# A change to a kernel

A Trainium2 kernel in raw Bass. Each change is traced through the code before it is run; then its result is given, and at the end why.

## The inputs

From the reference program:

~~~python
D_MODEL = 1024
BATCH = 1
SEQ = 1024
DEPTH = 1
CHUNK = 64
Q_BLOCK = 128
EPS = 1e-6
POOL_WIDTH = D_MODEL // 4
POOL_WINDOWS = (2, 4, 8, 16)
POOL_GROUPS = len(POOL_WINDOWS)
POOL_GROUP = POOL_WIDTH // POOL_GROUPS
GLA_WIDTH = D_MODEL // 4
GLA_HEADS = 4
GLA_HEAD_DIM = GLA_WIDTH // GLA_HEADS
GLA_GATE_RANK = 16
GLA_TAU = 16.0
FOX_WIDTH = D_MODEL - POOL_WIDTH - GLA_WIDTH
FOX_HEAD_DIM = 64
FOX_HEADS = FOX_WIDTH // FOX_HEAD_DIM
D_FF = ((-(-8 * D_MODEL // 3)) + 255) // 256 * 256
IN_SIZES = (POOL_WIDTH,
            GLA_WIDTH, GLA_WIDTH, GLA_WIDTH, GLA_WIDTH,
            GLA_GATE_RANK,
            FOX_WIDTH, FOX_WIDTH, FOX_WIDTH,
            FOX_HEADS)
IN_WIDTH = sum(IN_SIZES)
CTX_LEN = 256
GRID_W = 64
N_MIXERS = 3
N_ATTN = (DEPTH + 2) // N_MIXERS
N_FNET = (DEPTH + 1) // N_MIXERS
N_RWKV = DEPTH // N_MIXERS
NORM_EPS = 1e-6
DA_HEADS = 8
DA_HEAD_DIM = D_MODEL // DA_HEADS // 2
ROPE_BASE = 10000.0
SUBLN_EPS = 1e-5
FN_GROUPS = 8
def setup_inputs(seed=0):
    out = dict(first_inputs(seed))
    for name, value in second_inputs(seed + 1).items():
        if name != "x":
            out[name + "_2"] = value
    return out
def setup_inputs(seed=0):
    import zlib
    import numpy as np
    out = dict(_drawn_inputs(seed))
    spreads = {}
    factors = {'ln1': 3.414,
     'b_a': 3.943,
     'gla_gn': 8.0,
     'ln2': 4.226,
     'ln_f': 2.736,
     'ctx_2': 4.021,
     'c_ctx_2': 2.996,
     'norm_gain_2': 8.0,
     'ada_b_2': 3.912,
     'final_gain_2': 7.858,
     'da_lam_q_2': 8.0,
     'da_lam_k_2': 8.0,
     'da_subln_gain_2': 22.206}
    for name, (base, spread) in spreads.items():
        noise = np.random.default_rng([zlib.crc32(name.encode()), seed]).standard_normal(out[name].shape)
        drawn = base * np.exp(spread * noise) if base else spread * noise
        out[name] = jnp.asarray(drawn.astype(out[name].dtype))
    for name, factor in factors.items():
        out[name] = (out[name] * factor).astype(out[name].dtype)
    return out
~~~

## The kernel

This version passes the check below. Parts that the changes do not touch are left out, as marked.

~~~python
import math
from collections import namedtuple
from contextlib import ExitStack
import numpy as np
import concourse.bass as bass
from concourse import mybir
F32 = mybir.dt.float32
F32R = mybir.dt.float32r
U32 = mybir.dt.uint32
ACT = mybir.ActivationFunctionType
ALU = mybir.AluOpType
AX = mybir.AxisListType
P = 128
D = 1024
KT = D // P
# ... lines 16 to 65 left out
        self.psum = ctx.enter_context(nc.psum_tensor("psum", [P, 8 * 512], F32))
# ... lines 67 to 78 left out
        self.core, self.name, self.stack = core, name, ExitStack()
# ... lines 80 to 89 left out
    def __init__(self, ph, core, bufs, last, pieces, raws=2):
# ... lines 91 to 93 left out
        self.core, self.bufs, self.last, self.pieces = core, bufs, last, pieces
# ... lines 95 to 117 left out
        before = [x for x in range(c) if self.bufs[x] == b]
# ... lines 119 to 190 left out
    def __init__(self, ph, core, y, hi, lo, groups, width, gain, bias=None, first_bank=0, slots=None, tmp=None):
        self.core, self.y, self.hi_t, self.lo_t = core, y, hi, lo
        self.groups, self.width, self.gain, self.bias = groups, width, gain, bias
        self.bank, self.slots = (lambda n: core.ps[first_bank + n % 4]), slots or groups * width
# ... lines 195 to 238 left out
        self.core = core
# ... lines 240 to 245 left out
    def pair(self, i, c, first=False):
        b, use = ((0, i * 2 + 4), (1, i + 5), (0, i * 2 + 5))[c]
# ... lines 248 to 257 left out
        b, use, free = tile
# ... lines 259 to 262 left out
        b, use, _ = tile
# ... lines 264 to 266 left out
        b, use, _ = tile
# ... lines 268 to 271 left out
        b, use, _ = tile
# ... lines 273 to 282 left out
def mixers(core, mix, mix_at, gates):
# ... lines 284 to 294 left out
    with Phase(core, "fox") as ph, Phase(core, "gla") as pg, Phase(core, "gate") as pa, Phase(core, "in") as pi:
# ... lines 296 to 316 left out
        kc = pa.sb("kc", [P, 34], F32)
# ... lines 318 to 371 left out
        s = {n: ph.sem(n) for n in names.split()}
# ... lines 373 to 387 left out
        with nc.Block() as block:
            @block.sync
            def _(sync):
# ... lines 391 to 399 left out
                sync.dma_start(kc[:, :], d["shape_consts"][:, K_INVC:K_INVC + 34]).then_inc(s_pool_c, 16)
# ... lines 401 to 419 left out
            def _(pool):
# ... lines 421 to 436 left out
                def pooled(c):
                    src, dst = pool_bufs[1], pool_bufs[0]
                    pool.tensor_tensor(dst[:, 0:16], src[:, 0:16], kc[:, 16 * c:16 * c + 16], ALU.mult)
                    step(pool.tensor_scalar(dst[:, 16:SEQ], src[:, 16:SEQ], kc[:, 32 + c:33 + c], 1.0, ALU.mult, ALU.mult))
# ... lines 441 to 1156 left out
        self.core, self.feat, self.w_src, self.raw, self.wh, self.wl = core, feat, w_src, raw, wh, wl
# ... lines 1158 to 1233 left out
        self.core, self.rows, self.hi_t, self.lo_t, self.tmp, self.gain, self.bias = core, rows, hi, lo, tmp, gain, bias
# ... lines 1235 to 1272 left out
SecondHalf = namedtuple("SecondHalf", "sync pool act dve pe turn add scaled squares means roots inverse normalised whole "
                        "s_t s_add s_ss s_x s_x3 s_st3 s_hc s_gate_st mm wlo ahi alo raw_at hc x3_row row_loaded s_x1")
def second_half(core, ph, pg, pd, mix, mix_at, hid, hid_at):
# ... lines 1276 to 1317 left out
    s_cx, s_css, s_cms, s_crt, s_crec, s_cy, s_ct, s_chi, s_ctmp, s_clo, s_hc_st, s_hc = (
# ... lines 1319 to 1325 left out
    s_row, s_add, s_ss2, s_ms2, s_rt2, s_rec, s_mean = (
# ... lines 1327 to 1335 left out
    nothing = lambda _: None
    def rounds(eng, g, body, stages=()):
        first = len(stages) if g else 1
# ... lines 1339 to 1454 left out
    def squares(act, t, j):
        act.wait_ge(s_t if j else s_add, t + 1)
# ... lines 1457 to 1530 left out
    def add(dve, t):
# ... lines 1532 to 1534 left out
        dve.tensor_tensor(rows(t), core.psum[:, (t % 4) * 1024:(t % 4 + 1) * 1024], rows(t), ALU.add).then_inc(s_add, 1)
# ... lines 1536 to 1672 left out
    def pe_program(pe):
        ws.start_pieces(pe)
        op.pe_first(pe)
        first, second = range(0, 4), range(4, KT)
# ... lines 1677 to 1729 left out
        for g in range(2):
            def body(i, first, last):
                if g and last:
                    for t in range(4):
                        if t == 3:
                            pe.wait_ge(s_add, 6)
# ... lines 1736 to 1744 left out
                for b in range(2):
# ... lines 1746 to 1748 left out
                    for t in (0, 2, 3, 1) if first and b == 0 and g == 0 else range(4):
                        if g == 0 and first and b == 0 and t < 2:
                            pe.wait_ge(s_prod if t else s_silu, 2 * FT + 2)
                        if g and first and b == 0:
                            pe.wait_ge(s_add, t + 1)
# ... lines 1754 to 1756 left out
    return SecondHalf(sync_program, pool_program, act_program, dve_program, pe_program, turn, add, scaled, squares, means,
                      roots, inverse, normalised, whole, s_t, s_add, s_ss2, s_x, s_x3, s_st3, s_hc, s_gate_st, mm, wlo, ahi, alo,
# ... lines 1759 to 1785 left out
class HeadWeights:
    BUF = {"q": 0, "k": 1, "z": 0, "v": 1}
    SOURCE = {"q": 0, "k": 1, "v": 2, "z": 3}
    PIECES, FIRST = 10, 3
    def __init__(self, ph, core):
        self.core = core
# ... lines 1792 to 1797 left out
    def done(self, h, p):
        return h * self.PIECES + self.FIRST + p + 1
# ... lines 1800 to 1822 left out
        rh, rl = hi[:, k, at:at + n], lo[:, k, at:at + n]
        pe.matmul(out, wh, rh, start=(k == 0), stop=False)
        pe.matmul(out, wh, rl, start=False, stop=False)
        last = pe.matmul(out, wl, rh, start=False, stop=(k == KT - 1))
        if k == KT - 1:
            last.then_inc(self.piece_done, 1)
def differential_attention(core, ph, mix_at, lead):
    nc, d, ps, hc = core.nc, core.d, core.ps, lead.hc
    STEPS = 2 * NKT
    TILE = "qqkkkzz"
    FROM = (0, 1, 1, 0, 2, 0, 1)
    BANK = (1, 2, 1, 2, 1, 6, 7)
    V_FROM, V_BANK = (2, 0, 1), (6, 7, 6)
    CONTEXT = 2
    TURN_BANK, O_BANK, SS_BANK, VT_BANK = (7, 6, 5), (0, 3), (4, 7), (4, 2, 6)
    TURNS = len(TURN_BANK)
    VT = ((0, 4), (4, 4), (8, 2))
    def spread(units, slots):
        share, spent, out = sum(u[2] for u in units) / slots, 0.0, [[] for _ in range(slots)]
        for p, k, c in units:
            out[min(int(spent / share), slots - 1)].append((p, k))
            spent += c
        return out
    SHARING = 15
    before, *chunks = spread([(p, k, 0.5 if FROM[p] == CONTEXT else 1.0) for p in range(5) for k in range(KT)], SHARING + 1)
    chunks += [[] for _ in range(STEPS - SHARING)]
    end = [max(n for n in range(STEPS) if (p, KT - 1) in chunks[n]) for p in range(5)]
    z_and_v = spread([(p, k, 0.5 if p == 7 else 0.75 if p == 5 else 1.0) for p in range(5, 10) for k in range(KT)], 16)
    z_alone = spread([(p, k, 1.0) for p in range(5, 7) for k in range(KT)], 10) + [[] for _ in range(6)]
    ended = lambda slots: {n: p for n in range(16) for p, k in slots[n] if k == KT - 1}
    KB = 1024
    place = lambda name, shape, at, dt=F32: nc.alloc_sbuf_tensor_at(f"diff_{name}", shape, dt, offset=mix_at + at * KB)
    if True:
        pr = place("probs", [P, 8, NKEY], 0)
        pt = [place(n, [P, 2, HALF], at, F32R) for n, at in (("pt_hi", 40), ("pt_lo", 44))]
        vT = place("v_features", [P, NKEY], 64)
        qk = FullScores(NKEY, place)
        v = [place(n, [P, NKT, P], at, F32R) for n, at in (("v_hi", 95), ("v_lo", 100))]
        rope = place("rope_half", [P, 2, HALF], 105)
        rc = place("rope_cos", [P, HALF], 109)
        rsn = place("rope_sin", [P, HALF], 111)
        p1 = place("probs_1", [P, NKEY], 113)
        third = place("pt_third", [P, 2, HALF], 113, F32R)
        zs = place("silu_z", [P, SEQ], 118)
        ob = place("o", [P, HALF], 122)
        rt = ph.sb("rstd", [P, HALF], F32)
        ones = ph.sb("ones", [P, P], F32)
        nm = ph.sb("neg_max", [P, 2, 2], F32)
        rs = ph.sb("row_sum", [P, 2, 2], F32)
        rr = ph.sb("recip", [P, 2, 2], F32)
        nl = ph.sb("neg_lam_ratio", [P, 2], F32)
        first_hi, first_lo = ({c: place(f"first_{c}_{n}", [P, D], 16 + 8 * m + 4 * j, F32R) for m, c in enumerate("kz")}
                              for j, n in enumerate(("hi", "lo")))
        first_raw = {c: place(f"first_{c}_whole", [P, D], 16 + 8 * m + 4) for m, c in enumerate("kz")}
        ws = HeadWeights(ph, core)
        OUT_AT = {1: 48, 2: 56, 3: 105, 4: 69, 5: 77, 6: 85}
        LAST = HEADS2 - 1
        OUT_STEPS = {0: (0, 0), 3: (0, 1), 6: (0, 2), 9: (0, 3), 11: (0, 4), 12: (0, 5), 14: (0, 6), 15: (1, 0), 16: (1, 1),
                     17: (1, 2), 18: (1, 3)}
        ROW_STEPS, REST_STEPS = {3: 4, 6: 5, 9: 6, 14: 7}, {5: 4, 8: 5, 11: 6}
        FEATURE_STEPS = {0: 2, 2: 3, 4: 4, 7: 5, 9: 6}
        out_hi, out_lo, out_raw = {}, {}, {}
        for k, b in ((0, 1), (7, 0)):
            out_hi[k], out_lo[k], out_raw[k] = core.wh[:, b, :], core.wl[:, b, :], core.wraw[:, b, :]
        for k, at in OUT_AT.items():
            out_hi[k] = place(f"out_w{k}_hi", [P, D], at, F32R)[:, :]
            out_lo[k] = place(f"out_w{k}_lo", [P, D], at + 4, F32R)[:, :]
            out_raw[k] = place(f"out_w{k}_whole", [P, D], at + 4)[:, :]
        feat_raw = nc.alloc_sbuf_tensor_at("out_feat_whole", [P, KT, SEQ], F32, offset=core.hl_at)
        y = place("out_rows", [P, NT, D], 0)
        x3 = place("out_x", [P, 2, D], 32)
        fg = place("out_final_gain", [P, D], 40)
        gt = place("out_gt_row", [P, D], 64)
        out_sq = place("out_sq", [P, D], 118)
        oss = ph.sb("out_ss", [P, NT + 1], F32)
        OUT_BANKS = ((1, 1), (0, 4), (5, 1), (3, 4))
        out_w_loaded = lambda k: (lead.row_loaded[k], 32)
        feature_loaded = lambda k: (lead.s_x1[k], 32)
        x3_loaded = lambda t: (lead.s_x[t % 2], 16 * (NT // 2 + t // 2 + 1))
        so = {n: ph.sem(f"out_{n}") for n in ("w_hi_act w_hi_dve w_lo feat_hi feat_lo_pool feat_lo_dve mm read summed squares "
# ... lines 1903 to 1909 stand in the diff
        FIRST_VT_BANK = (6, 2, 6)
        FIRST_ROPE = {"q0": 16, "k0": 16, "k1": 32, "q1": 32}
        def first_bank(name):
            c, part, bank = FIRST[name]
            if part != CONTEXT:
                return ps[bank][:, :]
            return ps[bank][:, 0:CTX]
        names = ("rope cos_term shuffled sin_term rotated qk_hi qk_done v_copied z_copied z_done v_turned v_hi v_done "
                 "score0 score1 max0 max1 prob0 prob1 rsum nl comb scaled pt_turned pt_hi pt_lo pv_done o_copied ss_done ln "
                 "rstd o_step o_ready o_stored")
        s = {n: ph.sem(n) for n in names.split()}
        swap = [(j + 16) % 32 for j in range(32)]
        turned_hi = lambda n: pt[0][:, n % TURNS, :] if n % TURNS < 2 else third[:, 0, :]
        turned_lo = lambda n: pt[1][:, n % TURNS, :] if n % TURNS < 2 else third[:, 1, :]
        def heads(eng, scores, values, next_v=lambda h: None):
            scores(0, False, True)
            with eng.Fori(0, HEADS2 - 2) as i:
                values(i, True)
                next_v(i + 2)
                scores(i + 1, True, True)
            values(HEADS2 - 2, True)
            scores(HEADS2 - 1, True, False)
            values(HEADS2 - 1, False)
        with nc.Block() as block:
            @block.sync
            def _(sync):
                lead.sync(sync)
                sync.sem_inc(s["o_stored"], 16)
                def load(h, c, before):
                    ws.load(sync, h, c, d["da_w_in"][4 * h + ws.SOURCE[c], :, :], before)
                def load_rope(half):
                    sync.dma_start(rope[:, :, :], d["rope"][:, :, half * HALF:(half + 1) * HALF]).then_inc(s["rope"], 16)
                def second_rope(h):
                    sync.wait_ge(s["cos_term"], 4 * h + 1)
                    sync.wait_ge(s["sin_term"], 4 * h + 1)
                    load_rope(1)
                def first_rope(h):
                    sync.wait_ge(s["cos_term"], 4 * h + 3)
                    sync.wait_ge(s["sin_term"], 4 * h + 3)
                    load_rope(0)
                def store(h, g):
                    sync.wait_ge(s["o_ready"], 2 * h + g + 3)
                    sync.dma_start(d["o_feat"][h, :, g * HALF:(g + 1) * HALF], rt[:, :]).then_inc(s["o_stored"], 16)
                def scores(h, tail, more):
                    if tail:
                        store(h - 1, 1)
                    if more:
                        load(h + 1, "q", ws.done(h, 6))
                        load(h + 1, "k", ws.v_done(h + 1, 2))
                def values(h):
                    second_rope(h + 1)
                    load(h + 1, "z", ws.done(h + 1, 1))
                    first_rope(h + 1)
                    store(h, 0)
                def load_out_w(k):
                    sync.dma_start(out_raw[k], d["da_w_out"][k, :, :]).then_inc(out_w_loaded(k)[0], 16)
                def load_feature(k):
                    sync.dma_start(feat_raw[:, k, :], d["o_feat"][k, :, :]).then_inc(feature_loaded(k)[0], 16)
                def next_v(h):
                    load(h, "v", ws.done(h - 1, 4))
                sync.wait_ge(lead.s_st3, 64)
                for j in range(2):
                    kept = d["o_feat"][4 + 2 * j:6 + 2 * j, :, :].rearrange("t p n -> p t n")
                    sync.dma_start(hc[j][:, :, :].bitcast(F32).rearrange("p k n -> p (k n)").rearrange("p (t n) -> p t n", t=2),
                                   kept).then_inc(lead.s_hc, 16)
                sync.wait_ge(lead.mm, 2 * FT - 1)
                load(0, "q", None)
                sync.wait_ge(lead.mm, 2 * FT)
                load(0, "v", None)
                sync.wait_ge(lead.wlo, 2 * FT + 2)
                for c in "kz":
                    sync.dma_start(first_raw[c][:, :], d["da_w_in"][ws.SOURCE[c], :, :]).then_inc(s_first_loaded[c], 16)
                load_rope(0)
                for t in range(4, 8):
                    sync.wait_ge(lead.s_x3, t + 1)
                    sync.dma_start(d["x3"][t, :, :], lead.x3_row(t)).then_inc(lead.s_st3, 16)
                sync.wait_ge(s["cos_term"], 2)
                sync.wait_ge(s["sin_term"], 2)
                load_rope(1)
                sync.wait_ge(s["cos_term"], 4)
# ... lines 1990 to 2029 left out
            def _(pool):
                def sine_term(h, j):
                    pool.wait_ge(s["shuffled"], 4 * h + j + 1)
# ... lines 2033 to 2095 left out
            def _(act):
# ... lines 2097 to 2113 left out
                def v_copy(h, j, again=True):
                    n, at = CTX if V_FROM[j] == CONTEXT else HALF, V_FROM[j] * HALF
# ... lines 2116 to 2118 left out
                    act.activation(vT[:, at:at + n], ps[V_BANK[j]][:, 0:n], ACT.Copy).then_inc(s["v_copied"], 1)
# ... lines 2120 to 2207 left out
                        if slot in (12, 14) and not more:
                            feature_hi(slot // 2 - 6)
                def out_w_hi(k):
                    act.wait_ge(*out_w_loaded(k))
                    act.activation(out_hi[k], out_raw[k], ACT.Copy).then_inc(so["w_hi_act"], 1)
                def feature_hi(k):
                    act.wait_ge(*feature_loaded(k))
                    act.activation(core.hh[:, k, :], feat_raw[:, k, :], ACT.Copy).then_inc(so["feat_hi"], 1)
                def last_feature_hi(g):
                    act.wait_ge(s["o_ready"], 2 * LAST + g + 3)
                    act.activation(core.hh[:, LAST, g * HALF:(g + 1) * HALF], rt[:, :], ACT.Copy).then_inc(so["feat_hi"], 1)
                def values(h, more):
                    hi(h, 0)
                    hi(h, 1)
                    for n in range(STEPS):
                        if n + 2 < STEPS:
                            hi(h, n + 2)
                        if not more and n in FEATURE_STEPS:
                            feature_hi(FEATURE_STEPS[n])
                        if not more and n == 15:
                            last_feature_hi(0)
                        if more:
                            next_head(h + 1, n)
                        if n in (3, 5):
                            silu_z(h, (n - 3) // 2)
                        if n == 10:
                            output(h, 0)
                            square(h, 0)
                        if n == 12:
                            rstd(h, 0)
                def next_v(h):
                    ws.round_hi(act, h, "v")
                def sums(t, j, n):
                    lead.squares(act, t, j)
                    act.wait_ge(lead.s_ss, 8 + n)
                def first_v(name):
                    part = FIRST[name][1]
                    n, at = CTX if part == CONTEXT else HALF, part * HALF
                    act.wait_ge(ws.piece_done, first_done[name])
                    act.activation(vT[:, at:at + n], first_bank(name), ACT.Copy).then_inc(s["v_copied"], 1)
                def first_split(name):
                    c, part, _ = FIRST[name]
                    if part == CONTEXT:
                        act.wait_ge(ws.piece_done, first_done[name])
                    else:
                        act.wait_ge(s["rotated"], ROTATED.index(name) + 1)
                    for z in range(2):
                        if c == "q":
                            last = qk.round_q(act, rc, z, part * HALF, HALF, DH ** -0.5)
                        elif part == CONTEXT:
                            last = qk.round_k(act, first_bank(name), z, SEQ, CTX)
                        else:
                            last = qk.round_k(act, rc, z, part * HALF, HALF)
                        last.then_inc(s["qk_hi"], 1)
                def first_round(c):
                    b = ws.BUF[c]
                    act.wait_ge(s_first_loaded[c], 16)
                    act.activation(first_hi[c][:, :], first_raw[c][:, :], ACT.Copy).then_inc(s_first_hi[c], 1)
                    act.wait_ge(ws.loaded[b], 16)
                    act.sem_inc(ws.loaded[b], 16)
                    act.wait_ge(ws.hi[b], 1)
                    act.sem_inc(ws.hi[b], 1)
                rows = lead.turn
                ws.round_hi(act, 0, "q")
                sums(4, 0, 1)
                ws.round_hi(act, 0, "v")
                sums(5, 0, 2)
                sums(4, 1, 3)
                for k in range(3):
                    rows.act(act, 0, k)
                first_round("k")
                sums(6, 0, 4)
                rows.act(act, 0, 3)
                sums(5, 1, 5)
                rows.act(act, 0, 4)
                sums(7, 0, 6)
                rows.act(act, 0, 5)
                sums(6, 1, 7)
                rows.act(act, 0, 6)
                sums(7, 1, 8)
# ... lines 2288 to 2300 stand in the diff
                first_split("k1")
                for j in range(3):
                    v_hi(0, j, FIRST_VT_BANK)
                heads(act, scores, values, next_v)
                output(LAST, 1)
                square(LAST, 1, kept=True)
                rstd(LAST, 1)
                last_feature_hi(1)
                def out_squares(t, o, n):
                    act.wait_ge(so["summed"], n + 1)
                    act.activation(out_sq[:, o], y[:, t, o], ACT.Square, accum_out=oss[:, n:n + 1]).then_inc(so["squares"], 1)
                def out_root(t):
                    act.wait_ge(so["means"], t + 1)
                    act.activation(oss[:, t:t + 1], oss[:, t:t + 1], ACT.Sqrt).then_inc(so["roots"], 1)
                for t in range(NT - 1):
                    out_squares(t, slice(0, D), t)
                    out_root(t)
                out_squares(NT - 1, slice(0, HALF), NT - 1)
                out_squares(NT - 1, slice(HALF, D), NT)
                out_root(NT)
            @block.vector
            def _(dve):
                lead.dve(dve)
                dve.sem_inc(s["comb"], 1)
                dve.sem_inc(s["pt_lo"], TURNS)
                dve.sem_inc(s["o_step"], 1)
                dve.sem_inc(s["o_ready"], 2)
                dve.memset(ones[:, :], 1.0)
                def terms(h, j):
                    dve.wait_ge(s["rope"], 32 * h + (16, 32, 32, 48)[j])
                    dve.wait_ge(ws.piece_done, ws.done(h, j))
                    if j:
                        dve.wait_ge(s["qk_done"], 10 * h + 2 * j)
                    dve.tensor_tensor(rc[:, :], ps[BANK[j]][:, :], rope[:, 0, :], ALU.mult).then_inc(s["cos_term"], 1)
                    dve.stream_shuffle(rsn[:, :], ps[BANK[j]][:, :], swap).then_inc(s["shuffled"], 1)
                def rotated(h, j):
                    dve.wait_ge(s["cos_term"], 4 * h + j + 1)
                    dve.wait_ge(s["sin_term"], 4 * h + j + 1)
                    dve.tensor_tensor(rc[:, :], rc[:, :], rsn[:, :], ALU.add).then_inc(s["rotated"], 1)
                def qk_lo(h, j, z):
                    dve.wait_ge(s["qk_hi"], 10 * h + 2 * j + z + 1)
                    if j < 2:
                        last = qk.rest_q(dve, rc, z, FROM[j] * HALF, HALF, DH ** -0.5)
                    elif j < 4:
                        last = qk.rest_k(dve, rc, z, FROM[j] * HALF, HALF)
                    else:
                        last = qk.rest_k(dve, ps[BANK[4]], z, SEQ, CTX)
                    last.then_inc(s["qk_done"], 1)
                def v_lo(h, j, banks=VT_BANK):
                    at, n = VT[j]
                    dve.wait_ge(s["v_hi"], 3 * h + j + 1)
                    dve.tensor_tensor(v[1][:, at:at + n, :], ps[banks[j]][:, 0:n * P].rearrange("p (t m) -> p t m", t=n),
                                      v[0][:, at:at + n, :].bitcast(F32), ALU.subtract).then_inc(s["v_done"], 1)
                def maxes(h, qb, z):
                    dve.wait_ge(s[f"score{z}"], h * 8 + qb + 1)
                    dve.tensor_reduce(nm[:, qb % 2, z:z + 1], core.psum[:, 1536 * z:1536 * z + NKEY], AX.X, ALU.max,
                                      negate=True).then_inc(s[f"max{z}"], 1)
                def ratios(h, qb):
                    u = h * 8 + qb
                    b = qb % 2
                    dve.wait_ge(s["prob0"], u + 2)
                    dve.wait_ge(s["prob1"], u + 2)
                    dve.wait_ge(s["scaled"], u + 1)
                    dve.reciprocal(rr[:, b, :], rs[:, b, :]).then_inc(s["rsum"], 1)
                    dve.wait_ge(s["rsum"], u + 1)
                    dve.scalar_tensor_tensor(nl[:, b:b + 1], rr[:, b, 1:2], core.neglam[:, 0:1], rs[:, b, 0:1],
                                             ALU.mult, ALU.mult).then_inc(s["nl"], 1)
                def combine(h, qb):
                    u = h * 8 + qb
                    dve.wait_ge(s["nl"], u + 1)
                    dve.scalar_tensor_tensor(pr[:, qb, :], p1[:, :], nl[:, qb % 2:qb % 2 + 1], pr[:, qb, :],
                                             ALU.mult, ALU.add).then_inc(s["comb"], 1)
                def lo(h, n):
                    dve.wait_ge(s["pt_hi"], STEPS * h + n + 1)
                    dve.tensor_tensor(turned_lo(n), ps[TURN_BANK[n % TURNS]][:, :], turned_hi(n).bitcast(F32),
                                      ALU.subtract).then_inc(s["pt_lo"], 1)
                def gated(h, g):
                    c = 2 * h + g
                    dve.wait_ge(s["rstd"], c + 1)
                    dve.wait_ge(s["z_done"], 2 * h + 2)
# ... lines 2381 to 2442 left out
                def first_terms(name):
# ... lines 2444 to 2449 left out
                    dve.stream_shuffle(rsn[:, :], first_bank(name), swap).then_inc(s["shuffled"], 1)
                def first_rest(name):
                    c, part, _ = FIRST[name]
                    for z in range(2):
# ... lines 2454 to 2456 left out
                        elif part == CONTEXT:
# ... lines 2458 to 2479 left out
                first_terms("q0")
# ... lines 2481 to 2486 left out
                first_rest("q0")
                for k in range(5, KT):
                    rows.dve(dve, 1, k)
                first_terms("k0")
                rotated(0, 1)
                first_rest("k0")
                first_rest("kc")
# ... lines 2494 to 2548 left out
            def _(pe):
# ... lines 2550 to 2552 left out
                def contract(h, p, k, early=False):
                    c, ctx = TILE[p], FROM[p] == CONTEXT
                    if k == 0:
# ... lines 2556 to 2561 left out
                        elif p < 5:
                            pe.wait_ge(s["shuffled"], 4 * h + p - 1)
                        elif p == 5:
                            pe.wait_ge(s["v_done"], 3 * h + 3)
                        else:
                            pe.wait_ge(s["ln"], 2 * h + 1)
                            pe.wait_ge(s["shuffled"], 4 * h + 4)
# ... lines 2569 to 2571 left out
                def contract_v(h, j, k):
                    ctx = V_FROM[j] == CONTEXT
                    if k == 0:
                        if j == 0:
                            ws.wait_tile(pe, h, "v")
                        if j == 2:
                            pe.wait_ge(s["v_copied"], 3 * h + 1)
# ... lines 2579 to 2583 left out
                def turn_v(h, j, banks=VT_BANK):
                    at, n = VT[j]
                    pe.wait_ge(s["v_copied"], 3 * h + 3)
# ... lines 2587 to 2604 left out
                def turn(h, n, more):
# ... lines 2606 to 2608 left out
                    if n == 0 and more:
                        pe.wait_ge(s["v_copied"], 3 * h + 6)
# ... lines 2611 to 2633 left out
                def scores(h, tail, more):
                    for slot in range(16):
                        score(h, slot // 2, slot % 2, not tail)
                        if slot == 0 and tail:
                            squares(h - 1, 1)
                        for p, k in (z_and_v if more else z_alone)[slot]:
                            if p < 7:
                                contract(h, p, k, not tail)
                            else:
                                contract_v(h + 1, p - 7, k)
                def out_wait(t, k):
                    pe.wait_ge(so["w_lo"], k + 1)
                    if k < POOL_FEATURES:
                        pe.wait_ge(so["feat_lo_pool"], k + 1)
                    else:
                        pe.wait_ge(so["feat_lo_dve"], k - POOL_FEATURES + 1 + (k == LAST and t >= 4))
                    if k == 0 and t == 0:
                        pe.wait_ge(s["prob0"], 8 * HEADS2 + 1)
                    if k == 0 and t == 1:
                        pe.wait_ge(s["o_copied"], 4 * LAST + 3)
                        pe.wait_ge(s["ln"], 2 * LAST + 2)
                    if k == 0 and t == 2:
                        pe.wait_ge(s["pt_lo"], STEPS * HEADS2 + TURNS)
                    if k == 0 and t == 3:
                        pe.wait_ge(s["o_copied"], 4 * LAST + 5)
                        pe.wait_ge(s["ln"], 2 * LAST + 3)
                    if k == 0 and t >= 4:
                        pe.wait_ge(so["read"], t - 3)
                def out_products(t, k, cs=range(2)):
                    bank, step = OUT_BANKS[t % 4]
                    o = slice(t * P, (t + 1) * P)
                    for f, w, m in ((core.hh, out_hi, 0), (core.hh, out_lo, 1), (core.hl, out_hi, 2)):
                        for c in cs:
                            last = pe.matmul(ps[bank + c * step][:, :], f[:, k, o], w[k][:, c * HALF:(c + 1) * HALF],
                                             start=(k == 0 and m == 0), stop=(k == KT - 1 and m == 2))
                    if k == KT - 1:
                        last.then_inc(so["mm"], 1)
                def out_unit(t, k):
                    out_wait(t, k)
                    out_products(t, k)
                def values(h, more):
                    if more:
                        for p, k in before:
                            contract(h + 1, p, k)
                    turn(h, 0, more)
                    turn(h, 1, more)
                    for n in range(STEPS):
                        if n + 2 < STEPS:
                            turn(h, n + 2, more)
                        if n:
                            times_v(h, n)
                        if more:
                            for p, k in chunks[n]:
                                contract(h + 1, p, k)
                            if n in (16, 17):
                                if n == 16:
                                    pe.wait_ge(s["ln"], 2 * h + 2)
                                else:
                                    pe.wait_ge(s["shuffled"], 4 * h + 8)
                                turn_v(h + 1, n - 16)
                        if not more and n in OUT_STEPS:
                            out_unit(*OUT_STEPS[n])
                        if n == 0:
                            times_v(h, 0)
                        if n == 11:
                            squares(h, 0)
                    if more:
                        turn_v(h + 1, 2)
                def first(name, ks=range(KT), split=False):
                    c, part, _ = FIRST[name]
                    hi, lo = (hc[0], hc[1]) if part == CONTEXT else (core.hh, core.hl)
                    n, at = (CTX, 0) if part == CONTEXT else (HALF, part * HALF)
                    for k in ks:
                        if split:
                            pe.wait_ge(rows.lo, part * KT + k + 1)
                        own = (first_hi[c], first_lo[c]) if c == "k" else None
                        ws.contract(pe, c, first_bank(name), hi, lo, at, n, k, own)
                rows = lead.turn
                pe.wait_ge(lead.s_add, 7)
                ws.wait_tile(pe, 0, "q")
# ... lines 2714 to 2738 stand in the diff
                first("q1", range(0, 4))
                pe.wait_ge(s["shuffled"], 2)
                turn_v(0, 0, FIRST_VT_BANK)
                turn_v(0, 1, FIRST_VT_BANK)
                first("q1", range(4, KT))
                pe.wait_ge(s["v_done"], 1)
                turn_v(0, 2, FIRST_VT_BANK)
                heads(pe, scores, values)
                out_unit(1, 4)
                squares(LAST, 1)
                out_unit(0, 7)
                for k in range(5, KT):
                    out_unit(1, k)
                for t in range(2, NT - 1):
                    for k in range(KT):
                        out_unit(t, k)
                for k in range(KT):
                    out_wait(NT - 1, k)
                for c in range(2):
                    for k in range(KT):
                        out_products(NT - 1, k, (c,))
def program(nc, d):
    with ExitStack() as ctx:
        core = Core(nc, ctx, d)
        with ExitStack() as first:
            mix_at = next_place(nc)
            mix = first.enter_context(nc.sbuf_tensor("mix", [P, KT, SEQ], F32))
            with ExitStack() as rows:
                gate_rows = rows.enter_context(nc.sbuf_tensor("gate_rows", [P, SEQ], F32))
                mixers(core, mix, mix_at, gate_rows)
            core.clear_semaphores()
            hid_at = next_place(nc)
            hid = first.enter_context(nc.sbuf_tensor("hid", [P, FT, SEQ], F32))
            with Phase(core, "wo") as po, Phase(core, "gu") as pg, Phase(core, "down") as pd, Phase(core, "diff") as ph:
                lead = second_half(core, po, pg, pd, mix, mix_at, hid, hid_at)
                differential_attention(core, ph, mix_at, lead)
def feature_tiles(w):
    k, n = w.shape[0] // P, w.shape[1] // P
    return np.ascontiguousarray(w.reshape(k, P, n, P).transpose(2, 1, 0, 3).reshape(n, P, k * P))
def column(v):
    return v.reshape(-1, P).T
def shape_constants():
    c = np.zeros((P, NK), np.float32)
    p = np.arange(P)
    c[:, K_ID:K_ID + P] = np.eye(P)
    c[:, K_BLK:K_BLK + P] = p[:, None] // DH == p[None, :] // DH
    c[:, K_NEG:K_NEG + P] = np.where(p[None, :] > p[:, None], np.float32(NEG), 0)
    for t in range(2):
        window = np.where(p < 64, (2, 8)[t], (4, 16)[t])
        c[:, K_INVC + 16 * t:K_INVC + 16 * t + 16] = 1.0 / np.minimum(np.arange(1, 17)[None, :], window[:, None])
        c[:, K_INVW + t] = 1.0 / window
    c[:, K_SEL:K_SEL + 8] = p[:, None] % 32 == np.arange(8)[None, :]
    same = (p[:, None] // CHUNK == p[None, :] // CHUNK) & (p[:, None] <= p[None, :])
    mask = np.tile(same.astype(np.uint32), (1, 4))
    n = np.arange(SEQ)
    inv = (np.float32(10000.0) ** (-np.arange(0, 32, 2, dtype=np.float32) / np.float32(32))).astype(np.float32)
    pos = np.stack([n // 64, n % 64]).astype(np.float32)
    ang = (pos[(p % 64) // 32][:, :] * inv[p % 16][:, None]).astype(np.float32)
    sign = np.where((p % 32) < 16, -1.0, 1.0).astype(np.float32)[:, None]
    rope = np.ascontiguousarray(np.stack([np.cos(ang), sign * np.sin(ang)], axis=1).astype(np.float32))
    return c, mask, rope
def layout(i):
    f = lambda n: np.asarray(i[n])
    a = {}
    w = f("w_in")[0]
    pad = lambda *blocks: np.concatenate(blocks, axis=1)
    zeros = lambda n: np.zeros((D, n), w.dtype)
    pool, gq, gk, gv, gg, ga, fq, fk, fv, ff = np.split(w, np.cumsum([256, 256, 256, 256, 256, 16, 512, 512, 512]), axis=1)
    tile = lambda m, j: m[:, j * P:(j + 1) * P]
    order = [pad(ga, zeros(16), ff, zeros(88)), pool]
    for j in range(2):
        order += [tile(m, j) for m in (gq, gk, gv, gg)]
    for j in range(4):
        order += [tile(m, j) for m in (fq, fk, fv)]
    a["w_in"] = feature_tiles(np.concatenate(order, axis=1))
    wp = np.zeros((P, 2, P), w.dtype)
    for g in range(4):
        r = slice((g % 2) * 64, (g % 2 + 1) * 64)
        wp[r, g // 2, r] = f("w_pool")[0, g]
    a["w_pool"] = wp
# ... lines 2819 to 2825 left out
    da = np.split(f("da_w_in_2")[0], 4, axis=1)
# ... lines 2827 to 2854 left out
~~~

## The check

Each version is built for the chip and then run in the instruction-level simulator with its race detector on. The run must end, and the outputs must be finite and agree with the reference within bounds. A version can fail by a data race, a semaphore race, a deadlock, NaN or inf, wrong values, a read of memory that it has not written, or a refusal by the build. The simulator fills memory that was never written with NaN and refuses most reads of bytes that still belong to an earlier tile. The race detector takes semaphore waits and drains, with what follows from them, as order. Queue order serves between TensorE's matmuls and transposes, except in the row-tile case below; on another engine it does not order a compute instruction's write after an earlier compute instruction's read, whatever the distance. It also counts as data races, when nothing orders them, two engines on one PSUM bank and 32-partition quadrant, reads included; two matmuls from different row tiles of one tiling mode into one bank and quadrant; and two Pool instructions in which different Q7 cores both read or both write the same 16 partitions, the cores being counted from each operand's start partition. A wait on an engine's compute instruction covers its earlier compute instructions. Most reads of SBUF or PSUM bytes last written under another tensor's name are refused, padding included.

## Change 1, to the kernel above

~~~diff
--- before.py
+++ after.py
@@ -1903,7 +1903,7 @@
                                               "means roots inverse y_ready stored row gain").split()}
         ACT_ROWS, POOL_FEATURES = 4, 4
         s_first_loaded, s_first_hi, s_first_lo = ({c: ph.sem(f"first_{c}_{n}") for c in "kz"} for n in ("loaded", "hi", "lo"))
-        FIRST = {"q0": ("q", 0, 4), "v0": ("v", 0, 5), "k0": ("k", 0, 6), "vc": ("v", CONTEXT, 7), "kc": ("k", CONTEXT, 4),
+        FIRST = {"vc": ("v", CONTEXT, 7), "q0": ("q", 0, 4), "v0": ("v", 0, 5), "k0": ("k", 0, 6), "kc": ("k", CONTEXT, 4),
                  "k1": ("k", 1, 5), "v1": ("v", 1, 0), "q1": ("q", 1, 7)}
         first_done = {name: n + 1 for n, name in enumerate(FIRST)}
         ROTATED, SPLIT = ("q0", "k0", "k1", "q1"), ("q0", "k0", "kc", "k1", "q1")
@@ -2288,13 +2288,13 @@
                 rows.act(act, 0, 7)
                 lead.roots(act, 1)
                 first_round("z")
+                first_v("vc")
                 first_v("v0")
                 for k in range(4):
                     rows.act(act, 1, k)
                 first_split("q0")
                 for k in range(4, KT):
                     rows.act(act, 1, k)
-                first_v("vc")
                 for name in ("k0", "kc"):
                     first_split(name)
                 first_v("v1")
@@ -2714,25 +2714,27 @@
                 for k in range(4):
                     rows.pe(pe, 0, 4 + k)
                     first("q0", (k,), split=True)
-                first("q0", range(4, KT), split=True)
                 ws.wait_tile(pe, 0, "v")
+                pe.wait_ge(lead.s_hc, 32)
+                pe.wait_ge(lead.s_add, 8)
+                for k in range(4, KT):
+                    first("vc", range(2 * k - 8, 2 * k - 6))
+                    first("q0", (k,), split=True)
                 first("v0")
-                pe.wait_ge(lead.s_add, 8)
                 pe.wait_ge(s_first_lo["k"], 1)
                 first("k0", range(0, 2))
                 for k in range(4):
                     rows.pe(pe, 1, k)
                 first("k0", range(2, KT))
-                pe.wait_ge(lead.s_hc, 32)
+                pe.wait_ge(s["shuffled"], 1)
                 rows.pe(pe, 1, 4)
-                first("vc", range(0, 4))
+                first("kc", range(0, 3))
                 rows.pe(pe, 1, 5)
-                first("vc", range(4, KT))
+                first("kc", range(3, 6))
                 rows.pe(pe, 1, 6)
-                pe.wait_ge(s["shuffled"], 1)
-                first("kc")
+                first("kc", range(6, KT))
                 rows.pe(pe, 1, 7)
-                pe.wait_ge(s["v_copied"], 1)
+                pe.wait_ge(s["v_copied"], 2)
                 first("k1", split=True)
                 first("v1")
                 pe.wait_ge(s["v_copied"], 2)
~~~

### Trace

1. Hunks in order.
 - `FIRST`: `vc` moves to the front, so `first_done` becomes vc 1, q0 2, v0 3, k0 4, kc 5, k1 6, v1 7, q1 8. Banks stay vc 7, q0 4, v0 5, k0 6, kc 4, k1 5, v1 0, q1 7.
 - ScalarE: `first_v("vc")` moves ahead of `first_v("v0")`. It touches bank 7, `vT[:, 1024:1280]` and `s["v_copied"]`.
 - TensorE: `wait_tile` for "v", `s_hc >= 32` and `s_add >= 8` move ahead of q0's k=4. The vc products are interleaved with q0's. The wait `shuffled >= 1` moves ahead of `rows.pe(pe, 1, 4)`, kc is spread between row turns, and the wait before k1 rises from `v_copied` 1 to 2.

2. Does the numbering match TensorE's completion order? `piece_done` rises only at `if k == KT - 1`. The new loop runs k=4: vc 0,1 then q0 4; k=5: vc 2,3 then q0 5; k=6: vc 4,5 then q0 6; k=7: vc 6,7 then q0 7. The vc piece ends before q0's last product, giving 1 and 2. Then v0 gives 3, k0 (0..1, then 2..7) gives 4, kc (0..2, 3..5, 6..7) gives 5, k1 6, v1 7, q1 8. The Trainium skill (TensorE) has matmuls complete in program order. All eight counts agree with the dictionary, and every k from 0 to 7 is visited once per piece.

3. Do later users of absolute counts shift? `done(h, p) = 10h + 3 + p + 1` gives `done(0, 5) = 9` for the first z piece, still after eight pieces. `v1`, the last reader of head 0's v weights, remains at 7, and q1, the last reader of q, at 8. The pieces whose numbers change are vc, q0, v0 and k0; the printed waits on them go through `first_done[name]`. Waits in the omitted DVE lines cannot be read.

4. Is bank 7 free when vc starts? `add` for t=7 reads `core.psum[:, 3*1024:4*1024]`, banks 6 and 7, and increments `s_add` to 8. TensorE now waits `s_add >= 8` directly before the first vc product. Banks 4 and 5 belong to t=6, covered by the earlier `pe.wait_ge(lead.s_add, 7)`. Bank 6 for k0 sits after the moved wait too, so removing it from after v0 loses nothing.

5. Can the earlier `s_add >= 8` block TensorE for ever? ScalarE's `sums(7, 0, 6)` calls `squares` with j=0, waiting `s_add >= 8`, and stands before `rows.act(act, 0, 6)` and `(0, 7)`. The old q0 with `split=True` needed `rows.lo >= 8` for k=7. So add 7 already had to occur before q0 could end. A partial q0 signals nothing, since only k = KT-1 increments. All of `rows.pe(pe, 0, ...)` through 7 is issued before the new wait. Nothing TensorE now postpones feeds that addition.

6. Can the other two moved waits block? For `s_hc`, sync issues both hc loads after `s_st3 >= 64`, before it waits for `lead.mm` at 2·FT-1 and loads the q tile, which TensorE has already waited for in `ws.wait_tile(pe, 0, "q")`, so both hc loads are issued before this point and 32 is reached. For the v tile, sync loads it at `lead.mm >= 2 * FT`, and ScalarE rounds hi in `ws.round_hi(act, 0, "v")` before `sums(5, 0, 2)`. The engine and position of the low part are left out. If it stood behind an instruction needing q0's end it would hang; the printed lines show no such placement.

7. Two accumulation groups are now open together: vc in bank 7, q0 in bank 4. The PSUM page of the Trainium skill says a starting matmul clears bits over its own bank and written quadrants only. Different banks, so neither partial sum is lost. The kc group in bank 4 opens between row turns; the `lead.turn` construction is not printed, yet k0 in bank 6 and q0 in bank 4 are already kept open across `rows.pe`. Bank 4 for kc meets the same row banks as q0 did.

8. Is bank 4 free when kc starts at the new place? q0's readers are DVE's product and the shuffle in `first_terms("q0")`; `shuffled >= 1` comes from the latter and covers the former. The wait still precedes the first kc product, with `rows.pe(pe, 1, 4)` between.

9. Does waiting for `shuffled` before `rows.pe(1, 4)` form a cycle? `first_terms("q0")` needs piece 2, already issued. DVE would have to want row (1, 4) earlier. ScalarE runs `first_split("q0")`, waiting `rotated >= 1`, before `rows.act(act, 1, 4)`. If DVE's low part of that row subtracts the hi part, it needs that activation, hence q0's terms must come before it already. Rows (1, 0) to (1, 3) are issued by TensorE before the new wait. The printed DVE tail starts rows again at 5 after `first_rest("q0")`, which fits.

10. ScalarE's order: vc waits piece 1, v0 waits piece 3, then `rows.act(act, 1, 0..3)`. TensorE reaches piece 3 before any group-1 row. Its needs up to there include group-0 low parts, v weights, hc and `s_add`; what ScalarE does toward them is issued earlier on ScalarE. Then `s_first_lo["k"]` is preceded by `first_round("k")`, long before. No cycle shows.

11. `v_copied` now counts vc 1, v0 2, v1 3. k1 overwrites bank 5, v0's, and waits 2: exact. q1 overwrites bank 7, vc's, with a wait for 2: more than enough. `turn_v` waits 3, all. Had the k1 wait stayed at 1 it would be a race; it was raised.

12. What lies under `vT[:, 1024:1280]` when it is written earlier? `vT` is at 64 KB from `mix_at`, so these bytes are 68 to 69 KB, inside `hid` (from 32 KB on, 4 KB per tile: tile 9). Its reads that make the operands of the down products come before those products, which precede vc on TensorE, and `piece_done >= 1` covers them. Whether `second_half` puts a group-1 row buffer there is left out. The neighbouring 64 to 66 KB are already written by `first_v("v0")` at this stage, which suggests the zone is free without proving it.

13. Other operands: vc reads `hc[0]`, `hc[1]` with 256 columns and v's tile in buffer 1, while q0 uses buffer 0. kc and k0 use `first_hi["k"]`, low part waited for before k0. The context split of kc on ScalarE waits for `first_done["kc"]` = 5, unchanged.

14. Weighing: counts, banks and waits were renumbered consistently. The riskiest new access is vc's product into bank 7, closed by `pe.wait_ge(lead.s_add, 8)`; next is k1 into bank 5, closed by `v_copied >= 2`. What remains is unseen: the low part of v and the earlier tenant of 68 KB. The forecast is a pass.

Verdict before the run: it passes the check (chance of passing: 87 in 100).

### Result

The version passed the check.

## Why change 1 passed

A near version failed with a data race:

~~~text
PsumBankConflict: PSUM bank conflict (core 0): PE WRITE(psum) and the earlier DVE READ(psum) both use PSUM bank 7, partitions 0-31, and nothing orders them: the earlier instruction is DVE instruction #747 and engine PE is only synchronized with DVE instructions through #746.
Prior Instruction I-6744 : DVE TensorTensor wait:S[down_x7]>=16 out=[dt.float32@hid_set+3072:[[22528, 128], [1, 1024]]] in=[dt.float32@psum_set+3072:[[4096, 128], [1, 1024]], dt.float32@hid_set+3072:[[22528, 128], [1, 1024]]] op=AluOpType.add  update:S[down_added]++1
[cut]
~~~

From that version to this one:

~~~diff
--- before.py
+++ after.py
@@ -2717,9 +2717,9 @@
                 ws.wait_tile(pe, 0, "v")
                 pe.wait_ge(lead.s_hc, 32)
+                pe.wait_ge(lead.s_add, 8)
                 for k in range(4, KT):
                     first("vc", range(2 * k - 8, 2 * k - 6))
                     first("q0", (k,), split=True)
                 first("v0")
-                pe.wait_ge(lead.s_add, 8)
                 pe.wait_ge(s_first_lo["k"], 1)
                 first("k0", range(0, 2))
~~~

The change starts `first("vc", ...)` in bank 7 between the q0 products, before v0. The last `add`, t = 7, reads `core.psum[:, (t % 4) * 1024:(t % 4 + 1) * 1024]`, columns 3072 to 4095, which are banks 6 and 7. The only earlier printed wait on `s_add` in this stretch, `pe.wait_ge(lead.s_add, 7)`, covers t = 6, banks 4 and 5. So `pe.wait_ge(lead.s_add, 8)` must stand before the first vc product, and here it does.

The near version kept that wait after `first("v0")`. Its message names DVE TensorTensor I-6744 reading `psum_set+3072`, 1024 wide, with the update `down_added`, and says PE is synchronized only through DVE #746 while the add is #747. The PE instruction is cut; it is likely the first vc matmul. The PSUM page of the Trainium skill gives the same rule: guard by bank and quadrant, since a collision raises an error.

The earlier wait cannot hang on its own account: ScalarE's `sums(7, 0, 6)` already needs `s_add` at 8 before rows 6 and 7 of group 0, and TensorE has issued all group-0 rows by then. The copy counts also follow the new order, vc 1 and v0 2, so k1 into bank 5 waits for 2.

The trace in hindsight. Step 4 decided it, naming banks 6 and 7 for t = 7 and the wait directly before vc. Recounted: pieces 1 to 8, `done(0, 5)` = 9, copies 1, 2, 3, row low part 8, and tile 9 of `hid` at 68 KB. Step 11 claims too much in saying that k1's wait left at 1 would be a race: k1's first product also waits for `rows.lo` at 9, and ScalarE runs `rows.act(act, 1, 0)` after `first_v("v0")`, so if that row's low part is made from its high part, as step 9 supposes, the copy of bank 5 is ordered already. Steps 3, 6, 7, 9 and 12 leaned on left-out lines: DVE waits, the v low part, the row banks, the DVE row order and the earlier tenant of `vT`. The pass settles these doubts for the simulator: no hang from the v low part or the row order, and no fault at 68 KB. A chip run is not run.

To carry over. When a matmul group is issued earlier, find the last reader of its own PSUM bank and check that the wait covering that reader moved ahead of the group's first product; a wait placed for a neighbouring group may cover only other banks.
